# A change to a kernel

A Trainium2 kernel in Tile. Each change is traced through the code before it is run; then its result is given, and at the end why.

## The inputs

From the reference program:

~~~python
D_MODEL = 1024
BATCH = 1
SEQ = 512
DEPTH = 2
GRID_W = 64
CTX_LEN = 256
N_MIXERS = 2
N_ATTN_LAYERS = (DEPTH + N_MIXERS - 1) // N_MIXERS
N_RET_LAYERS = DEPTH // N_MIXERS
HEAD_DIM = 64
N_HEADS = D_MODEL // HEAD_DIM
N_KV_HEADS = N_HEADS // 4
GQA_GROUP = N_HEADS // N_KV_HEADS
WINDOW = 128
ATTN_BLOCK = 128
ATTN_PROJ = (N_HEADS + 2 * N_KV_HEADS) * HEAD_DIM
RET_HEADS = D_MODEL // 256
RET_QK_DIM = D_MODEL // RET_HEADS
RET_V_DIM = 2 * D_MODEL // RET_HEADS
RET_VWIDTH = 2 * D_MODEL
RET_CHUNK = 128
RET_PROJ = 2 * D_MODEL + 2 * RET_VWIDTH
D_FF = -(-8 * D_MODEL // (3 * 256)) * 256
ROPE_BASE = 10000.0
EPS = 1e-6
NEG_INF = -1e30
kernel_name = 'hybrid_swa_sink_retention_dit'
_drawn_inputs = setup_inputs
def setup_inputs(seed: int = 0) -> dict:
    key = jax.random.key(seed)
    ks = jax.random.split(key, 19)
    f32 = jnp.float32
    def nrm(k, shape, scale):
        return jax.random.normal(k, shape, f32) * scale
    gamma = 1.0 - 2.0 ** (-5.0 - np.arange(RET_HEADS))
    decay_init = jnp.asarray(np.log(gamma / (1.0 - gamma)), dtype=f32)
    return {
        'x': nrm(ks[0], (BATCH, SEQ, D_MODEL), 1.0),
        'c': nrm(ks[1], (BATCH, D_MODEL), 1.0),
        'ctx': nrm(ks[2], (BATCH, CTX_LEN, D_MODEL), 1.0),
        'c_ctx': nrm(ks[3], (D_MODEL,), 1.0),
        'ada_w': nrm(ks[4], (DEPTH, D_MODEL, 6 * D_MODEL), 0.5 * D_MODEL ** -0.5),
        'ada_b': nrm(ks[5], (DEPTH, 6 * D_MODEL), 0.02),
        'norm1_g': 1.0 + nrm(ks[6], (DEPTH, D_MODEL), 0.02),
        'norm2_g': 1.0 + nrm(ks[7], (DEPTH, D_MODEL), 0.02),
        'ffn_w_in': nrm(ks[8], (DEPTH, D_MODEL, 2 * D_FF), D_MODEL ** -0.5),
        'ffn_w_out': nrm(ks[9], (DEPTH, D_FF, D_MODEL), D_FF ** -0.5),
        'attn_w_qkv': nrm(ks[10], (N_ATTN_LAYERS, D_MODEL, ATTN_PROJ), D_MODEL ** -0.5),
        'attn_q_norm': 1.0 + nrm(ks[11], (N_ATTN_LAYERS, HEAD_DIM), 0.02),
        'attn_k_norm': 1.0 + nrm(ks[12], (N_ATTN_LAYERS, HEAD_DIM), 0.02),
        'attn_sink': nrm(ks[13], (N_ATTN_LAYERS, N_HEADS), 0.5),
        'attn_w_o': nrm(ks[14], (N_ATTN_LAYERS, N_HEADS * HEAD_DIM, D_MODEL), (N_HEADS * HEAD_DIM) ** -0.5),
        'ret_w_qkvg': nrm(ks[15], (N_RET_LAYERS, D_MODEL, RET_PROJ), D_MODEL ** -0.5),
        'ret_decay_logit': decay_init[None, None, :] + nrm(ks[16], (N_RET_LAYERS, 2, RET_HEADS), 0.01),
        'ret_gn_g': 1.0 + nrm(ks[17], (N_RET_LAYERS, RET_VWIDTH), 0.02),
        'ret_w_o': nrm(ks[18], (N_RET_LAYERS, RET_VWIDTH, D_MODEL), RET_VWIDTH ** -0.5),
    }
def setup_inputs(seed=0):
    import zlib
    import numpy as np
    out = dict(_drawn_inputs(seed))
    spreads = {}
    factors = {'norm1_g': 7.681,
     'norm2_g': 6.412,
     'attn_q_norm': 8.0,
     'attn_k_norm': 8.0,
     'attn_sink': 8.0,
     'ret_gn_g': 8.0}
    for name, (base, spread) in spreads.items():
        noise = np.random.default_rng([zlib.crc32(name.encode()), seed]).standard_normal(out[name].shape)
        drawn = base * np.exp(spread * noise) if base else spread * noise
        out[name] = jnp.asarray(drawn.astype(out[name].dtype))
    for name, factor in factors.items():
        out[name] = (out[name] * factor).astype(out[name].dtype)
    return out
~~~

## The kernel

This version passes the check below. Parts that the changes do not touch are left out, as marked.

~~~python
import math
from contextlib import ExitStack
import concourse.bass as bass
import concourse.tile as tile
from concourse import mybir
from concourse._compat import with_exitstack
F32 = mybir.dt.float32
F32R = mybir.dt.float32r
BF16 = mybir.dt.bfloat16
AF = mybir.ActivationFunctionType
ALU = mybir.AluOpType
P = 128
D = 1024
KT = D // P
SX = 512
SC = 256
# ... lines 17 to 21 left out
FFN_GROUPS = (2, 4, 4, 4, 4, 4)
RH = 4
EPS = 1e-6
UNITS = (4, 5, 8, 6)
WO_ADA = [(0, d) for d in range(7)] + [(1, 2)]
SPLIT_AT = (2, 4)
HALVES = (slice(0, 256), slice(256, 512))
C_ADAB = 0
C_G = C_ADAB + 96
C_QG = C_G + 32
C_KG = C_QG + 1
C_SINK = C_KG + 1
C_DEC = C_SINK + 16
C_GN = C_DEC + 8
C_EPS = C_GN + 16
C_C = C_EPS + 1
N_SMALL = C_C + 16
# ... lines 39 to 46 stand in the diff
    mult, add, sub = ALU.mult, ALU.add, ALU.subtract
    PSUM = bass.MemoryType.PSUM
    NTOK = (SX, SC)
    cp = ctx.enter_context(tc.tile_pool(name="cp", bufs=1, reuse_waits="tile"))
    rp = ctx.enter_context(tc.tile_pool(name="rp", bufs=1, reuse_waits="tile"))
    psJ = ctx.enter_context(tc.tile_pool(name="psJ", bufs=1, reuse_waits="tile", space=PSUM))
    def T(pool, cols, tag, bufs, dt=F32):
        return pool.tile([P, cols], dt, tag=tag, bufs=bufs, name=tag)
    def pj(n=512):
        return T(psJ, 512, "pj", 2)[:, :n]
# ... lines 57 to 63 left out
    mods = {(l, s): cp.tile([P, 6, 8], F32, name=f"mod{l}{s}") for l in range(2) for s in range(2)}
    acol = {(l, s, w): cp.tile([P, 8], F32, name=f"acol{l}{s}{w}")
# ... lines 66 to 75 left out
    def after(ins, others):
        for o in others:
            tc.add_manual_dep(ins.ins, o.ins.name, order, reason="table set turn")
# ... lines 79 to 82 left out
    def lnexp(*args, **kw):
        ins = nc.scalar.activation(*args, **kw)
        after(ins, [turn["pre"]])
        turn["lnexp"].append(ins)
    def silu(out_, in_):
        ins = nc.scalar.activation(out_, in_, AF.Silu)
        after(ins, turn["silu"][:1] or turn["lnexp"])
        turn["silu"].append(ins)
    def fold_gain(l, s, which, d0=0, d1=8):
        g0 = (2 * l + which) * 8
        nc.vector.scalar_tensor_tensor(acol[l, s, which][:, d0:d1], mods[l, s][:, 3 * which + 1, d0:d1], 1.0,
                                       gm2[:, g0 + d0:g0 + d1], add, mult)
    wpos, wsel = [0], [0]
    def w_raw(pool=None, bufs=2):
        raw = T(pool or rp, 1024, "wraw", bufs)
        nc.sync.dma_start(raw, wst[wpos[0]])
        wpos[0] += 1
        return raw
    def w_parts(pool, own=2):
        bufs = own
        if wsel[0] % (2 + own) < 2:
            pool, bufs = rp, 2
        wsel[0] += 1
        return T(pool, 1024, "whi", bufs, F32R), T(pool, 1024, "wlo", bufs, F32R)
    def next_w(pool, own=2, raw=None):
        raw = raw or w_raw()
        hi, lo = w_parts(pool, own)
        nc.scalar.copy(hi, raw)
        nc.vector.tensor_tensor(lo, raw, hi, op=sub)
        return hi, lo
    def mm3(o, w, x, first, last):
        whi, wlo = w
        xhi, xlo = x
        nc.tensor.matmul(o, whi, xhi, start=first, stop=False)
        nc.tensor.matmul(o, wlo, xhi, start=False, stop=False)
        return nc.tensor.matmul(o, whi, xlo, start=False, stop=last)
    def project(w, hs, o):
        for k in range(KT):
            mm3(o, (w[0][:, k * P:(k + 1) * P], w[1][:, k * P:(k + 1) * P]), hs[k], k == 0, k == KT - 1)
    def project_pair(ws, hs, os, between=None):
        for k in range(KT):
            for w, o in zip(ws, os):
                ins = mm3(o, (w[0][:, k * P:(k + 1) * P], w[1][:, k * P:(k + 1) * P]), hs[k], k == 0, k == KT - 1)
            if k == 2 and between:
                between([ins])
    def split(t, hi, lo):
        nc.scalar.copy(hi, t)
        return nc.vector.tensor_tensor(lo, t, hi, op=sub)
    def load_stream(s):
        res = []
# ... lines 133 to 143 left out
    def t_sq(n):
        return T(rp, 512, "sq", 2)[:, :n]
    def t_hn(n):
        return T(rp, 512, "hn", 2)[:, :n]
    def t_y(s):
        return T(rp, NTOK[s], f"y{s}", 1)
    def neg_half_rstd(y, z, tot, count):
        lnexp(y, tot, AF.Ln, scale=1.0 / count, bias=eps)
        lnexp(y, y, AF.Exp, scale=-0.5)
        nc.scalar.activation(z, y, AF.Square, scale=0.5 / math.sqrt(count))
        nc.vector.scalar_tensor_tensor(z, tot, count * EPS, z, add, mult)
        nc.vector.scalar_tensor_tensor(y, z, -0.75, y, add, mult)
    ssq = [None, None]
    def add_square(s, k, t, c=slice(None), eng=nc.vector, tmp=t_sq):
        if k == 0:
            if c.start in (None, 0):
                ssq[s] = t_y(s)
            return nc.scalar.activation(ssq[s][:, c], t[:, c], AF.Square)
        sq = tmp(NTOK[s])[:, c]
        ins = nc.scalar.activation(sq, t[:, c], AF.Square)
        eng.tensor_tensor(ssq[s][:, c], ssq[s][:, c], sq, op=add)
        return ins
    def rms(s, c=slice(None), bank=pj, behind=()):
        y = ssq[s][:, c]
        n = y.shape[1]
# ... lines 169 to 178 stand in the diff
        if t is None:
            t = t_hn(y.shape[1])
        nc.vector.scalar_tensor_tensor(t, res[k][:, c], acol[l, s, which][:, k:k + 1], y, mult, mult)
        hi, lo = h[0][:, c], h[1][:, c]
        b = mods[l, s][:, 3 * which, k:k + 1]
        nc.scalar.activation(hi, t, AF.Identity, bias=b)
        return nc.vector.scalar_tensor_tensor(lo, t, b, hi, add, sub)
    def norm_mod(l, s, which, res):
        h = []
        for k in range(KT):
            h.append(h_tiles(s))
            last = modulate(l, s, which, k, res, h[k])
        return h, last
# ... lines 192 to 214 stand in the diff
    ccol = cp.tile([P, 8, 32], F32, name="ccol")
    nc.vector.memset(ccol, 0.0)
    silu(ccol[:, :, 0:2], sm_t[:, C_C:C_C + 16].rearrange("p (k s) -> p k s", s=2))
    ln_exp_turn()
    def unit_load(u):
        w = []
# ... lines 221 to 240 stand in the diff
                nc.vector.tensor_tensor(mods[0, s][:, part, d0:d0 + 4], tv[:, s, :],
                                        sm_t[:, C_ADAB + 4 * u:C_ADAB + 4 * u + 4], op=add)
        return finish
    def ada_quarter_load(q):
        w = []
        for i in range(4):
            w.append(T(st_p, 1024, "adan", 8))
            nc.sync.dma_start(w[i], adaQ[q, i // 2, i % 2])
        return w
    def ada_quarter(q, w, fill):
        o = pT()[:, 0:256]
        for part in range(2):
            for k2 in range(4):
                for j in range(4):
                    k = 2 * k2 + j // 2
                    c0 = (k % 4) * 256 + j % 2 * P
                    nc.tensor.matmul(o[32 * j:32 * j + 32, part * P:(part + 1) * P], ccol[:, k, :],
                                     w[2 * part + k // 4][:, c0:c0 + P], start=k2 == 0, stop=k2 == 3)
        rows = T(cp, 256, "rows", 2)
        nc.scalar.copy(rows, o)
        fill()
        t = pT()[:, 0:256]
        for part in range(2):
            nc.tensor.transpose(t[:, part * P:(part + 1) * P], rows[:, part * P:(part + 1) * P], ident)
        tv = t.rearrange("p (f h d c) -> p c h f d", f=2, h=2, d=2)
        bias = sm_t[:, C_ADAB:C_ADAB + 16].rearrange("p (f d) -> p f d", f=2)[:, :, 2 * q:2 * q + 2]
# ... lines 267 to 273 left out
    akv = A.enter_context(tc.tile_pool(name="akv", bufs=1, reuse_waits="tile"))
    psS = ExitStack()
    ps_v = psS.enter_context(tc.tile_pool(name="psS", bufs=1, reuse_waits="tile", space=PSUM))
    St = ExitStack()
    st_p = St.enter_context(tc.tile_pool(name="st", bufs=1, reuse_waits="tile"))
    h = [[], []]
    raw = []
# ... lines 281 to 293 left out
    wq = [ada_quarter_load(0)]
# ... lines 295 to 319 left out
        rms(s, bank=pT)
    def hidden0(s, *ks, between=()):
        y, ts = ssq[s], []
# ... lines 323 to 340 left out
    def values(s, q, tiles=None):
        first = None
# ... lines 343 to 356 left out
        c1 = ada_quarter(0, wq[0], lambda: busy(256))
        busy(SX)
        hidden0(0, 0, 1, between=(split_low,))
# ... lines 360 to 366 left out
        c1 = ada_quarter(1, wq[1], lambda: values(0, 0, (0, 1)))
# ... lines 368 to 370 left out
        rms(1, bank=pT)
        keys(0, 1)
        c1 = ada_quarter(2, wq[2], lambda: values(0, 1, (0, 1)))
# ... lines 374 to 379 left out
        c1 = ada_quarter(3, wq[3], lambda: keys(1, 0))
# ... lines 381 to 385 left out
        c1 = ada_unit(UNITS[0], wu[0])
# ... lines 387 to 389 left out
        c1 = ada_unit(UNITS[1], wu[1])
# ... lines 391 to 395 left out
        c1 = ada_unit(UNITS[2], wu[2])
# ... lines 397 to 400 left out
        c1 = ada_unit(UNITS[3], wu[3])
    St.close()
    At = ExitStack()
    ap = At.enter_context(tc.tile_pool(name="ap", bufs=1, reuse_waits="tile"))
# ... lines 405 to 410 left out
        nc.scalar.activation(a, o, AF.Identity, scale=qk_gain[:, 1:2])
# ... lines 412 to 433 left out
    def make_q(j, raw=None):
# ... lines 435 to 442 left out
        def shape(s):
            n = NTOK[s]
            sq, qn = t_sq(n), t_hn(n)
            nc.scalar.activation(qn, o[s], AF.Identity, scale=qk_gain[:, 0:1])
            nc.scalar.activation(sq, o[s], AF.Square)
            sqs.append(sq)
            if s == 0:
                sw = t_y(s)
                nc.vector.stream_shuffle(sw, qn, swap16)
                nc.gpsimd.tensor_tensor(qn, qn, rope0[:, 0:512], op=mult)
                nc.vector.tensor_tensor(sw, sw, rope0[:, 512:1024], op=mult)
                nc.vector.tensor_tensor(qn, qn, sw, op=add)
            qa = T(ap, 512, "q", 9, F32R)
            if s == 0:
                qb = T(ap, 512, "q", 9, F32R)
            else:
                qa, qb = qa[:, 0:SC], qa[:, SC:2 * SC]
            nc.scalar.copy(qa[0:64, :], qn[0:64, :])
            nc.scalar.copy(qb[64:128, :], qn[64:128, :])
            nc.vector.tensor_tensor(qa[64:128, :], qn[0:64, :], qa[0:64, :], op=sub)
            nc.vector.tensor_tensor(qb[0:64, :], qn[64:128, :], qb[64:128, :], op=sub)
            q[2 * j, s] = qa
            q[2 * j + 1, s] = qb
# ... lines 466 to 489 left out
    wsel[0] = 2
# ... lines 491 to 515 left out
    psA2 = At.enter_context(tc.tile_pool(name="psA2", bufs=1, reuse_waits="tile", space=PSUM))
# ... lines 517 to 520 left out
    class Block:
# ... lines 522 to 527 left out
        def score(self, i):
# ... lines 529 to 546 left out
            for c0, w, m0, parts in runs:
                bank = pS()[:, :w]
# ... lines 549 to 577 left out
        def output(self):
            g, s, b = self.g, self.s, self.b
            O = pO()[:, :256]
            for ki, (t, tt) in enumerate(zip(self.keys, self.tt)):
                vg = vt[t][:, g * HD:(g + 1) * HD]
                f, l = ki == 0, ki == len(self.keys) - 1
                for e in range(2):
                    ins = nc.tensor.matmul(O[64 * e:64 * e + 64, :], vg, tt[:, 256 * e:256 * e + 256], start=f, stop=l)
                    if f:
                        tc.add_manual_dep(ins.ins, self.last.ins.name, run_dep, reason="value products in one run")
            if g == NKV - 1:
                if b == 0:
                    for e in range(2):
                        o_t[s][2 * g + e] = h_tiles(s)
                for e in range(2):
                    hi, lo = o_t[s][2 * g + e]
                    cs = slice(b * P, b * P + P)
                    split(O[:, e * P:e * P + P], hi[:, cs], lo[:, cs])
                return
            if b % 2 == 0:
                o_raw[g, s, b // 2] = T(rp, 512, "res", 12)
            dst = o_raw[g, s, b // 2].rearrange("p (e b q) -> p e b q", e=2, b=2)[:, :, b % 2, :]
            nc.vector.tensor_copy(dst, O.rearrange("p (e q) -> p e q", e=2))
    def attend(g, s, b):
        blk = Block(g, s, b)
        for i in range(4):
            blk.score(i)
        for ki in range(len(blk.keys)):
            blk.turn(ki)
# ... lines 607 to 618 stand in the diff
        piece()
    rope_key(kn[2])
    key_factor(2)
    for e in range(2):
        kx[2 + e] = key_parts(e, kn[2])
    dec = sm_t[:, C_DEC:C_DEC + 8]
    lg = cp.tile([P, 8], F32, name="lg")
    t1 = cp.tile([P, 8], F32, name="lg_t1")
    t2 = cp.tile([P, 8], F32, name="lg_t2")
    t3 = cp.tile([P, 8], F32, name="lg_t3")
    nc.scalar.activation(t1, dec, AF.Abs)
    lnexp(t1, t1, AF.Exp, scale=-1.0)
    nc.vector.tensor_scalar(t2, t1, 2.0, None, op0=add)
    nc.vector.reciprocal(t2, t2)
    nc.vector.tensor_tensor(t1, t1, t2, op=mult)
    nc.vector.tensor_tensor(t2, t1, t1, op=mult)
    NTERM = 10
    nc.vector.tensor_scalar(t3, t2, 1.0 / (2 * NTERM + 1), None, op0=mult)
    for k in range(NTERM - 1, 0, -1):
        nc.vector.scalar_tensor_tensor(t3, t3, 1.0 / (2 * k + 1), t2, add, mult)
    nc.vector.scalar_tensor_tensor(t3, t3, 1.0, t1, add, mult)
    nc.vector.tensor_scalar(t1, dec, 0.0, None, op0=ALU.min)
# ... lines 641 to 657 left out
    xr = load_stream(0)
    cres = load_stream(1)
    At.close()
    wo_p = A.enter_context(tc.tile_pool(name="wo", bufs=1, reuse_waits="tile"))
    cr = cond_rows(wo_p)
    wsel[0] = 0
    ada_wo = [(part, d) for part in (3, 4) for d in range(4, KT)]
    for d4 in range(0, KT, 4):
        w = [next_w(wo_p) for _ in range(4)]
        for s, res in ((0, xr), (1, cres)):
            for d in range(d4, d4 + 4):
                o = pj(NTOK[s])
                project(w[d - d4], o_t[s], o)
# ... lines 671 to 854 stand in the diff
    jt = T(qp, 1152, "jt", 1)
    nc.sync.dma_start(jt, jtab)
    def rope_pair(o, tag):
        res = []
        for op, f0, f1 in ((sub, cos1, sin1), (add, sin1, cos1)):
            a, b = t_hn(SX), t_sq(SX)
            nc.vector.tensor_tensor(a, o[0], f0, op=mult)
            nc.vector.tensor_tensor(b, o[1], f1, op=mult)
            nc.gpsimd.tensor_tensor(a, a, b, op=op)
            hi, lo = T(qp, 512, tag, 4, F32R), T(qp, 512, tag, 4, F32R)
            split(a, hi, lo)
            res.append((hi, lo))
        return res
    def strips(hd):
# ... lines 869 to 872 left out
        lnexp(dx[:, 0:384], jt[:, 0:384], AF.Exp, scale=nlb, bias=dcol[:, 2, hd:hd + 1])
        lnexp(dt_[:, 0:128], jt[:, 640:768], AF.Exp, scale=lf)
        lnexp(dt_[:, 128:256], jt[:, 768:896], AF.Exp, scale=lb)
        nc.vector.tensor_tensor(dt_[:, 0:256], dt_[:, 0:256], jt[:, 896:1152], op=mult)
        nc.vector.tensor_tensor(dx[:, 384:512], dt_[:, 0:128], dt_[:, 128:256], op=add)
        lnexp(dcx, jt[:, 0:640], AF.Exp, scale=lf, bias=dcol[:, 0, hd:hd + 1])
        lnexp(dt_, jt[:, 0:640], AF.Exp, scale=nlb, bias=dcol[:, 1, hd:hd + 1])
        nc.vector.tensor_tensor(dcx, dcx, dt_, op=add)
        return dx, dcx
    dx, dcx = strips(0)
    for hd in range(RH):
# ... lines 884 to 890 stand in the diff
                oo = pj()
                project(w, h[0], oo)
                o.append(oo)
        qh = rope_pair(o, "rq")
        wk = [next_w(qp), next_w(qp)]
        o = []
        for i in range(2):
            oo = pv()
            project(wk[i], h[0], oo)
            o.append(oo)
        kh = rope_pair(o, "rk")
        kch = []
        for i in range(2):
            oo = pj()[:, :SC]
            project(wk[i], h[1], oo)
            kk = T(qp, 512, "rkc", 2, F32R)
            split(oo, kk[:, 0:SC], kk[:, SC:])
            kch.append((kk[:, 0:SC], kk[:, SC:]))
        wv = [next_w(qp) for _ in range(4)]
        acc = [T(psR, 1024, "acc", 2), T(psR, 1024, "acc", 2)]
        ov = [acc[n // 2][:, (n % 2) * 512:(n % 2) * 512 + 512] for n in range(4)]
        def scores(m):
# ... lines 913 to 916 left out
            for k in range(KT):
                wk_ = wv[k // 2]
                cs = slice((k % 2) * 512, (k % 2) * 512 + 512)
                hi, lo = h[s][k]
# ... lines 921 to 926 left out
            kk = kh if s == 0 else kch
# ... lines 928 to 962 left out
        lnexp(r, var, AF.Ln, bias=eps)
# ... lines 964 to 975 left out
        for e in range(4):
            w = next_w(qp)
            go = pj()
            project(w, h[0], go)
            sg = T(qp, 512, "sg", 2)
            silu(sg, go)
            tp = pv()
# ... lines 983 to 986 left out
            hi, lo = T(qp, 512, "yt", 8, F32R), T(qp, 512, "yt", 8, F32R)
            split(sg, hi, lo)
            yt.append((hi, lo))
        w = []
        def out_tile(d, c):
            while len(w) * 2 <= d:
                w.append(next_w(qp))
            oo = pv()[:, c]
            for k in range(4):
                c0 = k * 256 + (d % 2) * P
                mm3(oo, (w[d // 2][0][:, c0:c0 + P], w[d // 2][1][:, c0:c0 + P]),
                    (yt[k][0][:, c], yt[k][1][:, c]), k == 0, k == 3)
            nc.vector.scalar_tensor_tensor(xr[d][:, c], oo, mods[1, 0][:, 2, d:d + 1], xr[d][:, c], mult, add)
        if hd < RH - 1:
            for d in range(KT):
# ... lines 1002 to 1008 stand in the diff
                out_tile(d, c)
                add_square(0, d, xr[d], c)
                if i == 1 and d == 1:
                    rms(0, HALVES[0])
                    for k in range(KT):
                        modulate(1, 0, 1, k, xr, hx[k], HALVES[0], hm[k][:, HALVES[0]])
        ahead = [[next_w(None), next_w(None)]]
        rms(0, HALVES[1])
# ... lines 1017 to 1023 stand in the diff
    ch = []
    for j in range(2):
        ch.append(_cols(qkv, 1024 + 128 * j, 128))
    wv = qkv[:, 1280:1536].reshape(KT, P, 256).transpose(1, 0, 2)
    ch += [wv[:, 0:4].reshape(P, 1024), wv[:, 4:8].reshape(P, 1024)]
    def q_tile(j):
        ch.append(_cols(qkv, 128 * j, 128))
    q_tile(0)
# ... lines 1032 to 1035 left out
    for d in range(KT):
        ch.append(_cols(wo0, 128 * d, 128))
    def ffn(w_in, w_out):
        def output(f0, gsz):
            nd = 1024 // (gsz * P)
            rows = w_out[f0 * P:(f0 + gsz) * P].reshape(gsz, P, D).transpose(1, 0, 2)
            for i in range(D // (nd * P)):
                ch.append(rows[:, :, i * nd * P:(i + 1) * nd * P].reshape(P, 1024))
        f0, prev = 0, None
        for gsz in FFN_GROUPS:
            for f in range(f0, f0 + gsz):
                ch.append(_cols(w_in, 128 * f, 128))
                ch.append(_cols(w_in, DFF + 128 * f, 128))
                if f == f0 and prev is not None:
                    output(*prev)
            prev = (f0, gsz)
            f0 += gsz
        output(*prev)
# ... lines 1054 to 1068 left out
def _angles(np, head_dim):
    ax = head_dim // 2
# ... lines 1071 to 1073 left out
    ac = ((pos % 64).astype(np.float32)[:, None] * inv).astype(np.float64)
# ... lines 1075 to 1089 left out
    cr, sr, cc, sc = _angles(np, 64)
# ... lines 1091 to 1093 left out
    cr, sr, cc, sc = _angles(np, 256)
# ... lines 1095 to 1106 left out
    crow = np.concatenate([c[0], c_ctx])[None]
# ... lines 1108 to 1120 left out
    adaN = np.ascontiguousarray(ada_w[0].reshape(4, 2, P, 12, 512).transpose(3, 0, 2, 1, 4).reshape(12, 4, P, D))
# ... lines 1122 to 1127 left out
def kernel(**inputs):
# ... lines 1129 to 1134 left out
    for name, a in arrs.items():
        arrays[f"in_{name}_dram"] = a
        args.append(nc.dram_tensor(f"in_{name}_dram", a.shape, mybir.dt.from_np(a.dtype),
                                   kind="ExternalInput").ap())
    args.append(nc.dram_tensor("out_0_dram", (P, KT, SX), F32, kind="ExternalOutput").ap())
# ... lines 1140 to 1144 left out
~~~

## The check

Each version is built for the chip and then run in the instruction-level simulator with its race detector on. The run must end, and the outputs must be finite and agree with the reference within bounds. A version can fail by a data race, a semaphore race, a deadlock, NaN or inf, wrong values, a read of memory that it has not written, or a refusal by the build. The simulator fills memory that was never written with NaN and refuses most reads of bytes that still belong to an earlier tile. Tile gives a tile its slot at its first write; tiles of one tag take their slots in the order in which the code first writes them, while other ready work may be reordered; a deadlock over slots is found when the kernel is built.

## Change 1, to the kernel above

~~~diff
--- before.py
+++ after.py
@@ -39,8 +39,7 @@
 NM = 7
 PRB = 7
 TTB = 6
-ADA_RATE = 3.5
-SHIFT_AT = 3
+ADA_RATE = 4.0
 @with_exitstack
 def dit_kernel(ctx, tc, xT, cT, crow, small, consts, masks, tabs0, tabs1, jtab, adaQ, adaN, adaT, wst, out):
     nc = tc.nc
@@ -169,10 +168,13 @@
         tot = bank()[:, :n]
         after(nc.tensor.matmul(tot, ones, y, start=True, stop=True), behind)
         neg_half_rstd(y, t_sq(n), tot, D)
+    hpool = [None]
+    def t_h(dt=F32R):
+        return T(hpool[0], 512, "h", 24, dt)
     def h_tiles(s):
-        hi = T(rp, 512, "h", 24, F32R)
+        hi = t_h()
         if s == 0:
-            return hi, T(rp, 512, "h", 24, F32R)
+            return hi, t_h()
         return hi[:, 0:SC], hi[:, SC:2 * SC]
     def modulate(l, s, which, k, res, h, c=slice(None), t=None):
         y = ssq[s][:, c]
@@ -192,23 +194,23 @@
     def gated_add(s, l, part, d, o, res):
         return nc.vector.scalar_tensor_tensor(res[d], o, mods[l, s][:, part, d:d + 1], res[d], mult, add)
     def cond_rows(pool):
-        cr = pool.tile([P, 2048], F32, name="crow_sb")
+        cr = T(pool, 2048, "crow", 1)
         nc.sync.dma_start(cr, crow.broadcast_to([P, 2048]))
         for i in range(2):
             silu(cr[:, i * 1024:(i + 1) * 1024], cr[:, i * 1024:(i + 1) * 1024])
         return cr
-    def ada_tile(l, part, d, streams, cr, pool, bufs, behind=()):
+    def ada_tile(l, part, d, streams, cr, behind=(), room=None):
         j = part * 8 + d
-        w = T(pool, 1024, "adaw", bufs)
+        w = T(room, 1024, "adaw", 4) if room else T(rp, 1024, "wraw", 2)
         nc.sync.dma_start(w, adaT[l, j])
         for s in streams:
-            junk = T(pool, 1024, "junk", 1, BF16)
+            junk = T(room, 1024, "junk", 1, BF16) if room else T(rp, 1024, "y0", 1, BF16)
             after(nc.vector.tensor_tensor_reduce(junk, w, cr[:, s * 1024:(s + 1) * 1024], 1.0,
                                                  sm_t[:, C_ADAB + l * 48 + j:C_ADAB + l * 48 + j + 1], mult, add,
                                                  mods[l, s][:, part, d:d + 1]), behind)
     A = ExitStack()
     psA = A.enter_context(tc.tile_pool(name="psA", bufs=1, reuse_waits="tile", space=PSUM))
-    hp = A.enter_context(tc.tile_pool(name="hA", bufs=1, reuse_waits="tile"))
+    hpool[0] = A.enter_context(tc.tile_pool(name="hA", bufs=1, reuse_waits="tile", side="right"))
     pT = lambda: T(psA, 512, "pT", 2)
     pO = lambda: T(psA, 512, "pO", 1)
     nc.sync.dma_start(cst, consts)
@@ -221,20 +223,18 @@
         for kk in range(4):
             w.append(T(st_p, 1024, "adan", 8))
             nc.sync.dma_start(w[kk], adaN[u, kk])
-        return w
-    def ada_unit(u, w):
+        return [t[:, a * 512:(a + 1) * 512] for t in w for a in range(2)]
+    def ada_unit(u, w, bank=pT):
         part, d0 = u // 2, u % 2 * 4
-        o = pT()[:, 0:P]
-        for kk in range(4):
-            for a in range(2):
-                for j in range(4):
-                    c0 = a * 512 + j * P
-                    nc.tensor.matmul(o[32 * j:32 * j + 32, :], ccol[:, 2 * kk + a, :], w[kk][:, c0:c0 + P],
-                                     start=kk + a == 0, stop=kk + a == 4)
+        o = bank()[:, 0:P]
+        for k in range(KT):
+            for j in range(4):
+                nc.tensor.matmul(o[32 * j:32 * j + 32, :], ccol[:, k, :], w[k][:, j * P:(j + 1) * P],
+                                 start=k == 0, stop=k == KT - 1)
         rows = T(cp, 256, "rows", 2)[:, 0:P]
         nc.scalar.copy(rows, o)
         def finish():
-            t = pT()[:, 0:P]
+            t = bank()[:, 0:P]
             nc.tensor.transpose(t, rows, ident)
             tv = t.rearrange("p (j c) -> p c j", c=32)
             for s in range(2):
@@ -607,12 +607,12 @@
         blk.output()
     def split_o(g):
         for e in range(2):
-            hi, lo = T(rp, 512, "h", 24, F32R), T(rp, 512, "h", 24, F32R)
+            hi, lo = t_h(), t_h()
             for bp in range(2):
                 cs = slice(bp * 256, bp * 256 + 256)
                 split(o_raw[g, 0, bp][:, e * 256:e * 256 + 256], hi[:, cs], lo[:, cs])
             o_t[0][2 * g + e] = (hi, lo)
-            oc = T(rp, 512, "h", 24, F32R)
+            oc = t_h()
             split(o_raw[g, 1, 0][:, e * 256:e * 256 + 256], oc[:, 0:SC], oc[:, SC:])
             o_t[1][2 * g + e] = (oc[:, 0:SC], oc[:, SC:])
     for piece in make_q(1):
@@ -671,184 +671,214 @@
                 ins = gated_add(s, 0, 2, d, o, res)
                 add_square(s, d, res[d])
                 if (s, d) in WO_ADA:
-                    ada_tile(0, *ada_wo.pop(0), (0, 1), cr, wo_p, 4, [ins])
+                    ada_tile(0, *ada_wo.pop(0), (0, 1), cr, [ins], wo_p)
                 if s == 1 and d == 4:
                     ln_exp_turn()
                     rms(0)
     assert not ada_wo
     A.close()
-    def ffn(l, streams, hs, halves, extra, done, ahead=(), hm=None, between=None):
-        F = ExitStack()
-        psF = F.enter_context(tc.tile_pool(name="psF", bufs=1, reuse_waits="tile", space=PSUM))
-        fp = F.enter_context(tc.tile_pool(name="fp", bufs=1, reuse_waits="tile"))
-        count = [0]
-        own = 4 if hm else 2
-        sA = []
-        def sums():
-            q1, q2 = HALVES
-            shift = mods[l, 0][:, 3]
-            sh2 = T(fp, 8, "sh2", 1)
-            nc.vector.tensor_tensor(sh2[:, 0:4], shift[:, 0:4], shift[:, 4:8], op=add)
-            for k in range(4):
-                t1, t2 = hm[k], hm[k + 4]
-                nc.vector.scalar_tensor_tensor(t2[:, q2], t1[:, q2], sh2[:, k:k + 1], t2[:, q2], add, add)
-                nc.vector.tensor_tensor(t1[:, q2], t1[:, q1], t1[:, q2], op=sub)
-                nc.vector.scalar_tensor_tensor(t1[:, q1], t2[:, q2], shift[:, k:k + 1], t1[:, q1], sub, sub)
-                nc.vector.scalar_tensor_tensor(t2[:, q1], t2[:, q1], shift[:, k + 4:k + 5], t1[:, q1], add, sub)
-                for t in (t2, t1):
-                    sA.append((T(fp, 512, "sA", 16, F32R), T(fp, 512, "sA", 16, F32R)))
-                    split(t, *sA[-1])
-        def operand_a(n):
-            if isinstance(n, int):
-                return lambda k: [a[:, HALVES[n % 2 if n < 3 else n == 3]] for a in sA[2 * k + (n in (2, 3))]]
-            c, k0 = HALVES[n[0] == "2"], 4 * (n[1] == "2")
-            return lambda k: [a[:, c] for a in hs[0][k0 + k]]
-        def hidden_seven(act):
-            g, u = w_raw(fp, 2), w_raw()
-            b = {"11": w_parts(fp, own)}
-            b["22"] = T(rp, 512, "h", 24, F32R), T(rp, 512, "h", 24, F32R)
-            b["14"], b["32"] = w_parts(fp, own), w_parts(fp, own)
-            l_, r_ = slice(0, 512), slice(512, 1024)
-            split(g, *b["11"])
-            nc.vector.tensor_tensor(g[:, l_], u[:, l_], g[:, l_], op=sub)
-            split(u[:, r_], *b["22"])
-            nc.vector.tensor_tensor(u[:, l_], u[:, r_], u[:, l_], op=sub)
-            nc.vector.tensor_tensor(u[:, r_], u[:, r_], g[:, l_], op=sub)
-            nc.vector.tensor_tensor(g[:, r_], g[:, r_], u[:, r_], op=sub)
-            split(u, *b["32"])
-            split(g, *b["14"])
-            def product(o, a, n, c0, first):
-                x = operand_a(a)
-                for k in range(4):
-                    ws = slice(c0 + k * P, c0 + (k + 1) * P)
-                    (whi, wlo), (xhi, xlo) = (a[:, ws] for a in b[n]), x(k)
-                    for i, (p, r) in enumerate(((whi, xhi), (wlo, xhi), (whi, xlo))):
-                        nc.tensor.matmul(o, p, r, start=first and k + i == 0, stop=k == 3 and i == 2,
-                                         skip_group_check=not first)
-            X, Y, Z = (T(psF, 512, n, 2)[:, 0:SC] for n in "XYZ")
-            t, up = t_hn(SX), t_sq(SX)
-            e1, e2 = T(rp, 512, "res", 12), T(rp, 512, "res", 12)
-            p1, z1, u2, u3 = e1[:, HALVES[0]], e1[:, HALVES[1]], e2[:, HALVES[0]], e2[:, HALVES[1]]
-            product(Y, "11", "11", 0, True)
-            nc.scalar.copy(p1, Y)
-            product(Z, 1, "14", 0, True)
-            nc.scalar.copy(z1, Z)
-            product(Y, 2, "32", 512, False)
-            nc.scalar.copy(u2, Y)
-            product(X, "12", "11", 512, True)
-            nc.vector.tensor_tensor(t[:, HALVES[0]], p1, X, op=add)
-            silu(t[:, HALVES[0]], t[:, HALVES[0]])
-            product(Y, 3, "32", 0, False)
-            nc.scalar.copy(u3, Y)
-            product(Z, 4, "22", 0, False)
-            nc.vector.tensor_tensor(up[:, HALVES[0]], u2, Z, op=add)
-            product(Y, "22", "14", 512, False)
-            nc.vector.tensor_tensor(up[:, HALVES[1]], u3, z1, op=add)
-            silu(t[:, HALVES[1]], Y)
-            nc.vector.tensor_tensor(t, t, up, op=mult)
-            hi, lo = T(fp, 512, "ax", 11, F32R), T(fp, 512, "ax", 11, F32R)
-            split(t, hi, lo)
-            act[0].append((hi, lo))
-            count[0] += 1
-        def hidden(act, first):
-            if hm and count[0] >= 3:
-                return hidden_seven(act)
-            w = ahead.pop(0) if ahead else [next_w(fp, own), next_w(fp, own)]
-            if hm and count[0] == 2:
-                sums()
-            if count[0] == SHIFT_AT:
-                wsel[0] += 2
-            for s, _ in streams:
-                n = NTOK[s]
-                if s == 0:
-                    gu = None if hm else T(psF, 1024, "gu", 2)
-                    hi, lo = T(fp, 512, "ax", 11, F32R), T(fp, 512, "ax", 11, F32R)
-                else:
-                    gu = T(psF, 512, "guc", 2)
-                    hl = T(fp, 512, "ac", 6, F32R)
-                    hi, lo = hl[:, 0:SC], hl[:, SC:]
-                go, uo = (gu[:, 0:n], gu[:, n:2 * n]) if gu else (T(psF, 512, "X", 2), T(psF, 512, "Y", 2))
-                for c in HALVES if count[0] < halves else (slice(0, n),):
-                    hc = [(a[:, c], b[:, c]) for a, b in hs[s]]
-                    if count[0] < max(halves, 1) and s == 0:
-                        project_pair(w, hc, (go[:, c], uo[:, c]), between if count[0] == 0 else None)
-                    else:
-                        project(w[0], hc, go[:, c])
-                        project(w[1], hc, uo[:, c])
-                t = (t_hn, t_sq)[s](n)
-                silu(t, go)
-                nc.vector.tensor_tensor(t, t, uo, op=mult)
-                last = split(t, hi, lo)
-                act[s].append((hi, lo))
-            extra(count[0], first, fp, [last])
-            count[0] += 1
-        def output(act, gsz, final):
-            nd = 1024 // (gsz * P)
-            w = []
-            def one(s, res, d):
-                while len(w) * nd <= d:
-                    w.append(next_w(fp, own))
-                wd = w[d // nd]
-                o = pj(NTOK[s])
-                for k in range(gsz):
-                    c0 = k * nd * P + (d % nd) * P
-                    mm3(o, (wd[0][:, c0:c0 + P], wd[1][:, c0:c0 + P]), act[s][k], k == 0, k == gsz - 1)
-                gated_add(s, l, 5, d, o, res)
-                if final:
-                    done(s, d, res[d])
-            if final:
-                for s, res in streams:
-                    for d in range(KT):
-                        one(s, res, d)
-            else:
-                for d in range(KT):
-                    for s, res in streams:
-                        one(s, res, d)
-        prev = None
-        for gsz in FFN_GROUPS:
-            act = {s: [] for s, _ in streams}
-            for f in range(gsz):
-                hidden(act, f == 0)
-                if f == 0 and prev is not None:
-                    output(*prev, False)
-            prev = (act, gsz)
-        output(*prev, True)
-        F.close()
-    gate2 = [(0, 5, d, (0, 1)) for d in range(KT)]
-    ada_q = [(1, part, d, (0, 1)) for part in (0, 1) for d in range(KT)]
-    ada_q += [(1, part, d, (0,)) for part in (2, 3, 4, 5) for d in range(KT)]
-    cr_f, ada_n = [None], [0]
-    def ada_step(i, first, pool, behind):
-        if i == 0:
-            cr_f[0] = cond_rows(pool)
-        for _ in range((2, 4, 2)[i] if i < 3 else 0):
-            ada_tile(*gate2.pop(0), cr_f[0], pool, 2, behind)
-        while not first and ada_q and ada_n[0] < ADA_RATE * (i - 2):
-            l, part, d, ss = ada_q.pop(0)
-            ada_n[0] += len(ss)
-            ada_tile(l, part, d, ss, cr_f[0], pool, 2, behind)
+    def product(o, a, b, c0, first):
+        for k in range(4):
+            ws = slice(c0 + k * P, c0 + (k + 1) * P)
+            (whi, wlo), (xhi, xlo) = (t[:, ws] for t in b), a(k)
+            for i, (p, r) in enumerate(((whi, xhi), (wlo, xhi), (whi, xlo))):
+                nc.tensor.matmul(o, p, r, start=first and k + i == 0, stop=k == 3 and i == 2,
+                                 skip_group_check=not first)
+    def quarter_sums(g, u):
+        l_, r_ = slice(0, 512), slice(512, 1024)
+        nc.vector.tensor_tensor(g[:, l_], u[:, l_], g[:, l_], op=sub)
+        nc.vector.tensor_tensor(u[:, l_], u[:, r_], u[:, l_], op=sub)
+        nc.vector.tensor_tensor(u[:, r_], u[:, r_], g[:, l_], op=sub)
+        nc.vector.tensor_tensor(g[:, r_], g[:, r_], u[:, r_], op=sub)
+    PLAIN = 4
+    WIDE = SX + SC
+    THIRDS = (slice(0, 384), slice(384, WIDE))
+    for s in range(2):
+        fold_gain(0, s, 1)
+    F = ExitStack()
+    psF = F.enter_context(tc.tile_pool(name="psF", bufs=1, reuse_waits="tile", space=PSUM))
+    hq = F.enter_context(tc.tile_pool(name="hq", bufs=1, reuse_waits="tile", side="right"))
+    fp = F.enter_context(tc.tile_pool(name="fp", bufs=1, reuse_waits="tile"))
+    quarter = lambda: T(hq, 768, "aq", 28, F32R)
+    parts = lambda t: (t[:, 0:384], t[:, 384:768])
+    bank = lambda n: T(psF, 512, n, 2)[:, 0:384]
+    fp32 = [T(fp, 2 * WIDE, "act", 5) for _ in range(4)]
+    tm = [fp32[k % 4][:, k // 4 * WIDE:(k // 4 + 1) * WIDE] for k in range(KT)]
+    A = {(k, i): parts(quarter()) for i in range(2) for k in range(KT)}
+    def shape(s, c, i, res):
+        for k in range(KT):
+            t = tm[k]
+            nc.vector.scalar_tensor_tensor(t[:, c], res[k], acol[0, s, 1][:, k:k + 1], ssq[s], mult, mult)
+            nc.scalar.activation(t[:, c], t[:, c], AF.Identity, bias=mods[0, s][:, 3, k:k + 1])
+            split(t[:, THIRDS[i]], *A[k, i])
+    def context_shape(behind):
+        rms(1, behind=behind)
+        shape(1, slice(SX, WIDE), 1, cres)
+    park = T(fp, 2048, "crow", 1)
+    def token_sums():
+        h1, h2 = THIRDS
+        for k in range(4):
+            t1, t2 = tm[k], tm[k + 4]
+            nc.vector.tensor_tensor(t2[:, h2], t1[:, h2], t2[:, h2], op=add)
+            nc.vector.tensor_tensor(t1[:, h2], t1[:, h1], t1[:, h2], op=sub)
+            nc.vector.tensor_tensor(t1[:, h1], t2[:, h2], t1[:, h1], op=sub)
+            nc.vector.tensor_tensor(park[:, k * 384:(k + 1) * 384], t2[:, h1], t1[:, h1], op=sub)
+            for n, t in ((1, t2[:, h2]), (3, t1[:, h2]), (2, t1[:, h1])):
+                S[n, k] = parts(quarter())
+                split(t, *S[n, k])
+    def last_sum():
+        for k in range(4):
+            S[4, k] = parts(quarter())
+            split(park[:, k * 384:(k + 1) * 384], *S[4, k])
+    S = {}
+    operand = {"11": lambda k: A[k, 0], "12": lambda k: A[k + 4, 0], "22": lambda k: A[k + 4, 1],
+               **{n: (lambda k, n=n: S[n, k]) for n in (1, 2, 3, 4)}}
+    def new_act():
+        return T(fp, 2 * WIDE, "act", 5, F32R)
+    def finish_half(a, i, t, up):
+        nc.vector.tensor_tensor(t, t, up, op=mult)
+        c = THIRDS[i]
+        split(t, a[:, c], a[:, c.start + WIDE:c.stop + WIDE])
+    def plain(f, w):
+        a = new_act()
+        if f == 0:
+            for i in range(2):
+                X, Y = bank("X"), bank("Y")
+                project_pair(w, [A[k, i] for k in range(KT)], (X, Y), None if i else context_shape)
+                t = t_hn(384)
+                silu(t, X)
+                finish_half(a, i, t, Y)
+            return a
+        ts = []
+        for i in range(2):
+            X = bank("X")
+            project(w[0], [A[k, i] for k in range(KT)], X)
+            ts.append(t_hn(384))
+            silu(ts[i], X)
+        for i in range(2):
+            Y = bank("Y")
+            project(w[1], [A[k, i] for k in range(KT)], Y)
+            finish_half(a, i, ts[i], Y)
+        return a
+    def seven():
+        g, u = w_raw(fp), w_raw()
+        b11 = w_parts(fp, 1)
+        b22 = T(fp, 512, "bhi", 1, F32R), T(fp, 512, "blo", 1, F32R)
+        split(g, *b11)
+        split(u[:, 512:1024], *b22)
+        quarter_sums(g, u)
+        b32, b14 = w_parts(fp, 1), w_parts(fp, 1)
+        split(u, *b32)
+        split(g, *b14)
+        X, Y, Z = bank("X"), bank("Y"), bank("Z")
+        c11, c12, c22, c21 = t_hn(384), t_hn(384), t_sq(384), t_sq(384)
+        a = new_act()
+        product(Y, operand["11"], b11, 0, True)
+        nc.scalar.copy(c11, Y)
+        product(X, operand["12"], b11, 512, True)
+        nc.vector.tensor_tensor(c11, c11, X, op=add)
+        silu(c11, c11)
+        product(Y, operand[2], b32, 512, False)
+        nc.scalar.copy(c12, Y)
+        product(Y, operand[3], b32, 0, False)
+        nc.scalar.copy(c22, Y)
+        product(Z, operand[1], b14, 0, True)
+        nc.vector.tensor_tensor(c22, c22, Z, op=add)
+        product(Y, operand["22"], b14, 512, False)
+        silu(c21, Y)
+        finish_half(a, 1, c21, c22)
+        product(Z, operand[4], b22, 0, False)
+        nc.vector.tensor_tensor(c12, c12, Z, op=add)
+        finish_half(a, 0, c11, c12)
+        return a
+    streams = ((0, xr, slice(0, SX)), (1, cres, slice(SX, WIDE)))
     def square_and_stats(s, d, t):
         add_square(s, d, t, eng=(nc.vector, nc.gpsimd)[s])
         if s == 1 and d == 1:
             ln_exp_turn()
             rms(0)
-    for s in range(2):
-        fold_gain(0, s, 1)
-    hx, _ = norm_mod(0, 0, 1, xr)
-    hc = []
-    def context_norm(l, which, to, behind, bank=pj):
-        rms(1, bank=bank, behind=behind)
-        to += norm_mod(l, 1, which, cres)[0]
-    ffn(0, ((0, xr), (1, cres)), (hx, hc), 0, ada_step, square_and_stats, between=lambda behind: context_norm(0, 1, hc, behind))
+    def spare_w():
+        raw, w = w_raw(), (T(fp, 1024, "wraw", 2, F32R), T(fp, 1024, "wraw", 2, F32R))
+        split(raw, *w)
+        return w
+    def output(acts, final):
+        gsz = len(acts)
+        nd = 1024 // (gsz * P)
+        w = []
+        def one(s, res, c, d):
+            while len(w) * nd <= d:
+                w.append(spare_w() if final and len(w) == 2 else next_w(fp, 1))
+            wd = w[d // nd]
+            o = pj(NTOK[s])
+            for k in range(gsz):
+                c0 = k * nd * P + (d % nd) * P
+                mm3(o, (wd[0][:, c0:c0 + P], wd[1][:, c0:c0 + P]),
+                    (acts[k][:, c], acts[k][:, c.start + WIDE:c.stop + WIDE]), k == 0, k == gsz - 1)
+            gated_add(s, 0, 5, d, o, res)
+            if final:
+                square_and_stats(s, d, res[d])
+        if final:
+            for st in streams:
+                for d in range(KT):
+                    one(*st, d)
+        else:
+            for d in range(KT):
+                for st in streams:
+                    one(*st, d)
+    def unit(u):
+        w = [T(hq, 768, "aq", 28)[:, 0:512] for _ in range(KT)]
+        for k in range(KT):
+            nc.sync.dma_start(w[k], adaN[u, k // 2][:, k % 2 * 512:k % 2 * 512 + 512])
+        return ada_unit(u, w, pj)
+    ada_q = [(1, part, d, (0, 1)) for part in (0, 1) for d in range(KT)]
+    ada_q += [(1, part, d, (0,)) for part in (2, 3, 4, 5) for d in range(KT)]
+    ada_n = 0
+    wsel[0] = 0
+    ahead = [[next_w(fp, 1), next_w(fp, 1)]]
+    ahead.append([next_w(fp, 1), spare_w()])
+    shape(0, slice(0, SX), 0, xr)
+    f, prev, cr, c1 = 0, None, None, None
+    for gsz in FFN_GROUPS:
+        acts = []
+        for i in range(gsz):
+            if f < PLAIN:
+                w = ahead.pop(0) if ahead else [next_w(fp, 1), next_w(fp, 1)]
+                acts.append(plain(f, w))
+                if c1:
+                    c1()
+                c1 = unit(10 + f) if f < 2 else None
+                if f == 1:
+                    token_sums()
+            else:
+                if f == PLAIN:
+                    last_sum()
+                acts.append(seven())
+            if f == PLAIN:
+                cr = cond_rows(fp)
+            while f >= PLAIN and i and ada_q and ada_n < ADA_RATE * (f - PLAIN):
+                l, part, d, ss = ada_q.pop(0)
+                ada_n += len(ss)
+                ada_tile(l, part, d, ss, cr)
+            if i == 0 and prev is not None:
+                output(prev, False)
+            f += 1
+        prev = acts
+    assert not ada_q
+    output(prev, True)
+    F.close()
     for l, s, w in ((1, 0, 0), (1, 1, 0), (1, 0, 1)):
         fold_gain(l, s, w)
     wsel[0] = 0
     wq = [next_w(None), next_w(None)]
+    hpool[0] = ctx.enter_context(tc.tile_pool(name="hR", bufs=1, reuse_waits="tile", side="right"))
     R = ExitStack()
     psR = R.enter_context(tc.tile_pool(name="psR", bufs=1, reuse_waits="tile", space=PSUM))
     qp = R.enter_context(tc.tile_pool(name="qp", bufs=1, reuse_waits="tile"))
     pv = lambda: T(psR, 512, "pv", 2)
     h = [norm_mod(1, 0, 0, xr)[0], []]
+    def context_norm(behind):
+        rms(1, bank=pv, behind=behind)
+        h[1] += norm_mod(1, 1, 0, cres)[0]
     rope1 = T(qp, 1024, "rope1", 1)
     nc.sync.dma_start(rope1.rearrange("p (a n) -> p a n", a=2), tabs1)
     cos1, sin1 = rope1[:, 0:512], rope1[:, 512:1024]
@@ -884,7 +914,7 @@
         o = []
         if hd == 0:
             o = [pj(), pj()]
-            project_pair(wq, h[0], o, lambda behind: context_norm(1, 0, h[1], behind, pv))
+            project_pair(wq, h[0], o, context_norm)
         else:
             for i in range(2):
                 w = next_w(qp)
@@ -1002,7 +1032,7 @@
                 out_tile(d, slice(0, SX))
             continue
         hx = [h_tiles(0) for _ in range(KT)]
-        hm = [T(rp, 512, "h", 24) for _ in range(KT)]
+        hm = [t_h(F32) for _ in range(KT)]
         ln_exp_turn()
         for i, c in enumerate(HALVES):
             for d in range(KT):
@@ -1017,7 +1047,114 @@
         for k in range(KT):
             modulate(1, 0, 1, k, xr, hx[k], HALVES[1], hm[k][:, HALVES[1]])
     R.close()
-    ffn(1, ((0, xr),), (hx,), 2, lambda *_: None, lambda s, k, t: nc.sync.dma_start(out[:, k, :], t), ahead, hm)
+    F = ExitStack()
+    psF = F.enter_context(tc.tile_pool(name="psF", bufs=1, reuse_waits="tile", space=PSUM))
+    fp = F.enter_context(tc.tile_pool(name="fp", bufs=1, reuse_waits="tile"))
+    sA = []
+    def sums():
+        q1, q2 = HALVES
+        shift = mods[1, 0][:, 3]
+        sh2 = T(fp, 8, "sh2", 1)
+        nc.vector.tensor_tensor(sh2[:, 0:4], shift[:, 0:4], shift[:, 4:8], op=add)
+        for k in range(4):
+            t1, t2 = hm[k], hm[k + 4]
+            nc.vector.scalar_tensor_tensor(t2[:, q2], t1[:, q2], sh2[:, k:k + 1], t2[:, q2], add, add)
+            nc.vector.tensor_tensor(t1[:, q2], t1[:, q1], t1[:, q2], op=sub)
+            nc.vector.scalar_tensor_tensor(t1[:, q1], t2[:, q2], shift[:, k:k + 1], t1[:, q1], sub, sub)
+            nc.vector.scalar_tensor_tensor(t2[:, q1], t2[:, q1], shift[:, k + 4:k + 5], t1[:, q1], add, sub)
+            for t in (t2, t1):
+                sA.append((T(fp, 512, "sA", 16, F32R), T(fp, 512, "sA", 16, F32R)))
+                split(t, *sA[-1])
+    def operand_a(n):
+        if isinstance(n, int):
+            return lambda k: [a[:, HALVES[n % 2 if n < 3 else n == 3]] for a in sA[2 * k + (n in (2, 3))]]
+        c, k0 = HALVES[n[0] == "2"], 4 * (n[1] == "2")
+        return lambda k: [a[:, c] for a in hx[k0 + k]]
+    def new_act():
+        return T(fp, 512, "ax", 11, F32R), T(fp, 512, "ax", 11, F32R)
+    def plain(f, w):
+        act = new_act()
+        go, uo = T(psF, 512, "X", 2), T(psF, 512, "Y", 2)
+        for c in HALVES if f < 2 else (slice(0, SX),):
+            hc = [(a[:, c], b[:, c]) for a, b in hx]
+            if f < 2:
+                project_pair(w, hc, (go[:, c], uo[:, c]))
+            else:
+                project(w[0], hc, go[:, c])
+                project(w[1], hc, uo[:, c])
+        t = t_hn(SX)
+        silu(t, go)
+        nc.vector.tensor_tensor(t, t, uo, op=mult)
+        split(t, *act)
+        return act
+    def seven():
+        g, u = w_raw(fp, 2), w_raw()
+        b11 = w_parts(fp, 4)
+        b22 = t_h(), t_h()
+        b14, b32 = w_parts(fp, 4), w_parts(fp, 4)
+        split(g, *b11)
+        split(u[:, 512:1024], *b22)
+        quarter_sums(g, u)
+        split(u, *b32)
+        split(g, *b14)
+        X, Y, Z = (T(psF, 512, n, 2)[:, 0:SC] for n in "XYZ")
+        t, up = t_hn(SX), t_sq(SX)
+        e1, e2 = T(rp, 512, "res", 12), T(rp, 512, "res", 12)
+        p1, z1, u2, u3 = e1[:, HALVES[0]], e1[:, HALVES[1]], e2[:, HALVES[0]], e2[:, HALVES[1]]
+        product(Y, operand_a("11"), b11, 0, True)
+        nc.scalar.copy(p1, Y)
+        product(Z, operand_a(1), b14, 0, True)
+        nc.scalar.copy(z1, Z)
+        product(Y, operand_a(2), b32, 512, False)
+        nc.scalar.copy(u2, Y)
+        product(X, operand_a("12"), b11, 512, True)
+        nc.vector.tensor_tensor(t[:, HALVES[0]], p1, X, op=add)
+        silu(t[:, HALVES[0]], t[:, HALVES[0]])
+        product(Y, operand_a(3), b32, 0, False)
+        nc.scalar.copy(u3, Y)
+        product(Z, operand_a(4), b22, 0, False)
+        nc.vector.tensor_tensor(up[:, HALVES[0]], u2, Z, op=add)
+        product(Y, operand_a("22"), b14, 512, False)
+        nc.vector.tensor_tensor(up[:, HALVES[1]], u3, z1, op=add)
+        silu(t[:, HALVES[1]], Y)
+        nc.vector.tensor_tensor(t, t, up, op=mult)
+        act = new_act()
+        split(t, *act)
+        return act
+    def output(acts, final):
+        gsz = len(acts)
+        nd = 1024 // (gsz * P)
+        w = []
+        for d in range(KT):
+            while len(w) * nd <= d:
+                w.append(next_w(fp, 4))
+            wd = w[d // nd]
+            o = pj()
+            for k in range(gsz):
+                c0 = k * nd * P + (d % nd) * P
+                mm3(o, (wd[0][:, c0:c0 + P], wd[1][:, c0:c0 + P]), acts[k], k == 0, k == gsz - 1)
+            gated_add(0, 1, 5, d, o, xr)
+            if final:
+                nc.sync.dma_start(out[:, d, :], xr[d])
+    f, prev = 0, None
+    for gsz in FFN_GROUPS:
+        acts = []
+        for i in range(gsz):
+            if f < 3:
+                w = ahead.pop(0) if ahead else [next_w(fp, 4), next_w(fp, 4)]
+                if f == 2:
+                    sums()
+                acts.append(plain(f, w))
+            else:
+                if f == 3:
+                    wsel[0] += 2
+                acts.append(seven())
+            if i == 0 and prev is not None:
+                output(prev, False)
+            f += 1
+        prev = acts
+    output(prev, True)
+    F.close()
 def _cols(w, n0, n):
     return w[:, n0:n0 + n].reshape(KT, P, n).transpose(1, 0, 2).reshape(P, KT * n)
 def _weight_stream(np, qkv, wo0, ffn_in, ffn_out, qkvg, wo1):
~~~

### Trace

1. Diff, in order.
 - Constants: `ADA_RATE` becomes 4.0 and `SHIFT_AT` goes.
 - `t_h`/`hpool`: tag "h" (24 slots) moves from `rp` to `hA`, later to `hR`, both on the right side.
 - `cond_rows` gets tag "crow". `ada_tile` without `room` borrows `rp` tags "wraw" and "y0".
 - `ada_unit` takes eight 512-column pieces and a bank argument.
 - `split_o` uses `t_h`.
 - First FFN rewritten: `hq` "aq" 28×768; `fp` tags act 5×1536, crow, wraw 2, whi/wlo 1, bhi/blo 1; `psF` X, Y, Z two each. It uses seven products on 384-token halves from f=4.
 - Layer 0 part 5 moves to `unit(10)` and `unit(11)`.
 - `hR` opens before the retention layer; `context_norm` is re-signed; `hm` uses `t_h(F32)`.
 - Second FFN written out, with `wsel[0] += 2` at f=3.

2. Space, first FFN, bytes per partition.
 - `hq`: 28×3072 = 86016.
 - `fp`: act 30720, crow 8192, wraw 8192, whi+wlo 8192, bhi+blo 4096, total 59392.
 - `rp` on the printed tags: wraw 8192, whi+wlo 16384, sq+hn 8192, y0+y1 3072, res 24576, total 60416.
 - Sum 205824, plus `cp`, whose full size is in left-out lines.
 - The passing second FFN has the same `rp` plus h 49152, and in `fp` wraw 8192, sA 32768, whi+wlo 32768, ax 22528, sh2 32, giving 205856 beside the same `cp`.
 - The new first FFN's sum is 32 bytes lower, and the new second FFN has the old sum. PSUM is X, Y, Z six banks plus `pj` two, which makes eight; `psA` is closed.

3. Are the "aq" slots enough?
 - `A` takes 16, leaving 12. `unit(10)` takes 8; `unit(11)` takes 4 free ones and 4 that unit 10 releases after its matmuls.
 - `token_sums` wants 12 (n = 1, 3, 2 for k 0..3), which come from the two units.
 - `last_sum` wants 4 more with 28 held. `operand` names A[k,0], A[k+4,0] and A[k+4,1], so A[0..3,1] are last read in `plain(3)`, and `last_sum` runs at f=4. The four slots exist.

4. Can "act" deadlock?
 - Four `fp32` tiles plus act f=0 fill 5 slots. The act of f=1 is first written in `finish_half`, and needs `fp32[0]`, whose last accesses are in `token_sums`, traced after `plain(1)`.
 - What does `token_sums` need? `tm`, `park`, and "aq" slots after unit 11's matmuls. Those need DMA data, `ccol` and a `pj` bank; none needs act f=1.
 - The product `nc.vector.tensor_tensor(t, t, up, op=mult)` is not held, so X and Y drain; only the `split` is held, and `hn` is not wanted by `token_sums`. Ready work may pass it, so the circle is open: k=0 of `token_sums` frees `fp32[0]`.
 - Middle trip: at f=6 acts 2..5 and 6 fill five slots, then `output(prev)` frees four. Last trip: 18..21 hold four.

5. Weight slots.
 - With own=1 the period is 3: rp, rp, fp. `ahead` takes all three plus `spare_w` on the two `fp` "wraw" slots.
 - `seven` takes three consecutive parts, one of each slot. b32 is both allocated and split before b14.
 - The final `output` holds four pairs through both streams: two `next_w`, `spare_w`, one `next_w`. Three slots plus the spare suffice, and the spare follows the last g tile.
 - The stream order g, u, first f of a group, then `output` matches `ffn` in `_weight_stream`. In the second FFN, three consecutive parts with period 6 use at most two `rp` or three `fp` slots, so the jump by 2 only changes pools.

6. Is the algebra right?
 - `quarter_sums` gives g = [T1 = B12−B11 | B21−T2], u = [T3 = B22−B12 | T2 = B22−T1]; b22 is split before u's right half changes.
 - `token_sums`: S1 = A21+A22, S3 = A11−A21, S2 = S1−A11, park = A12−S2 = S4. Each in-place line reads values still valid at that point.
 - Y: A11·B11, then +S2·T2 (copied to c12), +S3·T3 (to c22), +A22·(B21−T2) = C21. X adds A12·B21 for C11. Z is S1·T1, added to c22 (C22), then +S4·B22, added to c12 (C12).
 - Gate/up pairs: (c21, c22) into half 1, (c11, c12) into half 0. These agree.

7. PSUM accumulation. Y and Z continue with `start=False` after partial reads. The Trainium skill's PSUM page says engine reads leave `has_written` alone and that a synchronised read of a partial sum is allowed. X, Y and Z sit in separate banks, so no other `first_mm` clears their bits. The new `ada_unit` starts once per 32-row quadrant at k=0, within each quadrant's own zero region. Bank sharing between TensorE writes and reads is tracked by Tile, and two live tiles never share a bank.

8. Who writes what is read?
 - `shape(0)` fills columns 0:512 and splits 0:384; `context_shape` fills 512:768 at k==2 of the first pair, then splits 384:768, before i=1 reads A[k,1].
 - `rms(1)` precedes the first `silu(t, X)` in that turn, so the table order stands.
 - Part 5: u=10 gives d 0..3, u=11 gives 4..7, bias column 4u. Their `finish` calls run at f=1 and f=2, ahead of the first `output(prev)` at f=2. `adaN` has 12 units, so index 11 is inside.

9. Conditioning. `ada_q` counts 16·2 + 32 = 64. At f=5 the limit is 4; at f=20 it is 64 with i=2, so the list empties and the assert holds. "crow" reuse waits on `park`, last read in `last_sum`, traced before `cond_rows(fp)`. Junk is 1024 BF16 = 2048 bytes, exactly a "y0" tile; the old `ssq[0]` was last read in `shape(0)` and the new one is allocated in the final output.

10. Names and pools. `A` becomes a dict only after `A.close()`; `shape` inside `make_q` is local; pools on the right open one at a time (hA, hq, hR). Any use of the old `hp` would be in left-out lines and is not shown. New vector operands start at partition 0; no GpSimd operand in PSUM is added.

11. Forecast: no fault follows from the printed lines. The riskiest new access is the act write of f=1 against `fp32[0]`; `token_sums` depends on nothing behind that write, so the slot is freed. The first FFN's space sum stays 32 bytes below the earlier peak. The version is expected to pass.

Verdict before the run: it passes the check (chance of passing: 77 in 100).

### Result

The version passed the check. It also gave the right result on a Trainium2 chip.

## Why change 1 passed

A near version deadlocked:

~~~text
DeadlockException: Deadlock detected!
Tile whi_9091 (needed by I-9093, InstTensorCopy from kernel.py::109) is waiting for a slot of tag 'whi' (without tag= or offset=, a tile's tag is its name) of pool 'rp' (bufs=2); all of that tag's slots are held by whi_8972, whi_9051.
Tile wraw_9285 (needed by I-9286, InstDMACopy from kernel.py::97) is waiting for a slot of tag 'wraw' (without tag= or offset=, a tile's tag is its name) of pool 'rp' (bufs=2); all of that tag's slots are held by wraw_9089, wraw_9279.
If the tiles on a line above must be live at the same time, raise bufs= for their tag or give some of them another tag.
  line 1277, in kernel: with tile.TileContext(nc) as tc:
~~~

From that version to this one:

~~~diff
--- before.py
+++ after.py
@@ -798,4 +798,8 @@
             ln_exp_turn()
             rms(0)
+    def spare_w():
+        raw, w = w_raw(), (T(fp, 1024, "wraw", 2, F32R), T(fp, 1024, "wraw", 2, F32R))
+        split(raw, *w)
+        return w
     def output(acts, final):
         gsz = len(acts)
@@ -804,5 +808,5 @@
         def one(s, res, c, d):
             while len(w) * nd <= d:
-                w.append(next_w(fp, 1))
+                w.append(spare_w() if final and len(w) == 2 else next_w(fp, 1))
             wd = w[d // nd]
             o = pj(NTOK[s])
@@ -832,9 +836,5 @@
     wsel[0] = 0
     ahead = [[next_w(fp, 1), next_w(fp, 1)]]
-    raw = w_raw(fp), w_raw()
-    second = w_parts(fp, 1), (T(fp, 1024, "wraw", 2, F32R), T(fp, 1024, "wraw", 2, F32R))
-    for r, w in zip(raw, second):
-        split(r, *w)
-    ahead.append(second)
+    ahead.append([next_w(fp, 1), spare_w()])
     shape(0, slice(0, SX), 0, xr)
     f, prev, cr, c1 = 0, None, None, None
~~~

The tightest place is the final `output`. It runs all eight `d` of stream 0, then all eight of stream 1, with one list `w`. At `gsz` 4, `nd` is 2, so four pairs stay live until stream 1. With `own` 1, `w_parts` rotates over three whi slots: two in `rp`, one in `fp`.

The near version took all four with `next_w(fp, 1)`. A fourth turn returns to the slot of the first, which stream 1 still needs, while stream 0 at `d` 6 needs the fourth: a circle. The message fits: whi_9091 waits on `rp`, both slots held. Its raw is likely wraw_9089, and wraw_9279 and wraw_9285 likely the two loads of `wq`, stalled behind it; the message does not name the call.

Here `spare_w() if final and len(w) == 2` puts the third pair in the two `fp` "wraw" slots, idle after the last `seven()`, so only three turns are used. The older kernel's first FFN had `own` 2, hence four slots. The rule comes from the code's slot counts and the message.

The trace in hindsight. The forecast was right. Step 5 decided it: it counted four pairs held through both streams against three slots plus the spare, the very count on which the near version failed. The closing step instead named the act tile of f=1 as riskiest; that circle was indeed open, since k=0 of `token_sums` uses `tm[0]` and `tm[4]`, both in `fp32[0]`. Recounted: 205824 against 205856 bytes, 28 "aq" slots, and 64 ada counts reached at f=20. Step 2 left `cp` unsummed and step 10 left uses of `hp` open, both in left-out lines; the pass settles them for the build. The act and "aq" slot doubts are settled too, as the build found no deadlock.

To carry over. When a change cuts the slots of a rotating weight tag, count the pairs that one list keeps live across all streams, above all in a final pass whose loop order differs, against the slots of every pool in the rotation.
